# A change to a kernel

A Trainium2 kernel in Tile for eight cores. Each change is traced through the code before it is run; then its result is given, and at the end why.

## The inputs

From the reference program:

~~~python
D_MODEL = 1024
BATCH = 1
SEQ = 512
DEPTH = 2
GRID_W = 64
N_MIXERS = 2
NA_HEADS = 16
NA_HEAD_DIM = D_MODEL // NA_HEADS
NA_ROWS_MAX = 8
NA_KW = 16
NA_QB = 16
NA_KC = NA_QB + NA_KW
NEG_INF = -1e30
RW_HEAD = 64
RW_HEADS = D_MODEL // RW_HEAD
RW_DECAY_LORA = max(32, int(round(1.8 * D_MODEL ** 0.5 / 32)) * 32)
RW_ICLR_LORA = max(32, int(round(1.8 * D_MODEL ** 0.5 / 32)) * 32)
RW_GATE_LORA = max(32, int(round(0.6 * D_MODEL ** 0.8 / 32)) * 32)
RW_GN_EPS = 64e-5
D_FF = 2816
LN_EPS = 1e-5
DN_ALPHA = (2 * DEPTH) ** 0.25
DN_BETA = (8 * DEPTH) ** -0.25
kernel_name = "hybrid_natten_rwkv7_macaron_deepnorm"
_drawn_inputs = setup_float32
def setup_float32(seed: int = 0) -> dict:
    key = jax.random.key(0)
    ks = iter(jax.random.split(key, 32))
    D, F = D_MODEL, D_FF
    n_a = (DEPTH + 1) // 2
    n_b = DEPTH // 2
    nrm = lambda shape, s: jax.random.normal(next(ks), shape, jnp.float32) * s
    return {
        'x': nrm((BATCH, SEQ, D), 1.0),
        'ffn_w_in': nrm((DEPTH, 2, D, 2 * F), D ** -0.5),
        'ffn_w_out': nrm((DEPTH, 2, F, D), F ** -0.5 * DN_BETA),
        'ln_g': 1.0 + nrm((DEPTH, 3, D), 0.02),
        'ln_b': nrm((DEPTH, 3, D), 0.02),
        'na_w_qkv': nrm((n_a, D, 3 * D), D ** -0.5),
        'na_b_qkv': nrm((n_a, 3 * D), 0.02),
        'na_rpb': nrm((n_a, NA_HEADS, 2 * NA_ROWS_MAX - 1, 2 * NA_KW - 1), 0.02),
        'na_w_o': nrm((n_a, D, D), D ** -0.5 * DN_BETA),
        'na_b_o': nrm((n_a, D), 0.02),
        'rw_mix': jax.random.uniform(next(ks), (n_b, 6, D), jnp.float32),
        'rw_w_rkv': nrm((n_b, 3, D, D), D ** -0.5),
        'rw_w0': jax.random.uniform(next(ks), (n_b, 2, D), jnp.float32, -6.0, 0.0),
        'rw_w1': nrm((n_b, 2, D, RW_DECAY_LORA), D ** -0.5),
        'rw_w2': nrm((n_b, 2, RW_DECAY_LORA, D), 0.5 * RW_DECAY_LORA ** -0.5),
        'rw_a0': nrm((n_b, 2, D), 0.1),
        'rw_a1': nrm((n_b, 2, D, RW_ICLR_LORA), D ** -0.5),
        'rw_a2': nrm((n_b, 2, RW_ICLR_LORA, D), 0.5 * RW_ICLR_LORA ** -0.5),
        'rw_g1': nrm((n_b, D, RW_GATE_LORA), D ** -0.5),
        'rw_g2': nrm((n_b, RW_GATE_LORA, D), RW_GATE_LORA ** -0.5),
        'rw_k_k': 0.85 + nrm((n_b, D), 0.02),
        'rw_k_a': 1.0 + nrm((n_b, D), 0.02),
        'rw_r_k': nrm((n_b, RW_HEADS, RW_HEAD), 0.1),
        'rw_lnx_g': 1.0 + nrm((n_b, D), 0.02),
        'rw_lnx_b': nrm((n_b, D), 0.02),
        'rw_w_out': nrm((n_b, D, D), D ** -0.5 * DN_BETA),
    }
def setup_float32(seed=0):
    import zlib
    import numpy as np
    out = dict(_drawn_inputs(seed))
    spreads = {}
    factors = {'na_b_qkv': 6.971,
     'na_rpb': 33.338,
     'na_b_o': 3.519,
     'rw_w1': 8.0,
     'rw_w2': 8.0,
     'rw_a0': 7.185,
     'rw_k_k': 64.0,
     'rw_k_a': 8.0,
     'rw_lnx_g': 28.653,
     'rw_lnx_b': 27.211}
    for name, (base, spread) in spreads.items():
        noise = np.random.default_rng([zlib.crc32(name.encode()), seed]).standard_normal(out[name].shape)
        drawn = base * np.exp(spread * noise) if base else spread * noise
        out[name] = __import__('jax').numpy.asarray(drawn.astype(out[name].dtype))
    for name, factor in factors.items():
        out[name] = (out[name] * factor).astype(out[name].dtype)
    return out
def setup_inputs():
    return {k: jnp.asarray(v).astype(jnp.bfloat16) for k, v in setup_float32(0).items()}
~~~

## The kernel

This version passes the check below. Parts that the changes do not touch are left out, as marked.

~~~python
import math
from concourse import mybir
import concourse.bass as bass
BF = mybir.dt.bfloat16
F32 = mybir.dt.float32
ACT = mybir.ActivationFunctionType
ALU = mybir.AluOpType
AX = mybir.AxisListType
C8 = ("core_a", "core_b", "hbm")
G8 = [list(range(8))]
ALPHA = 4 ** 0.25
LN_EPS = 1e-5
# ... lines 13 to 32 left out
def kernel(tc, ins, outs):
# ... lines 34 to 36 left out
    with (
        tc.sbuf_pool(name="wt", bufs=1) as wp,
        tc.sbuf_pool(name="cst", bufs=1) as cp,
# ... lines 40 to 42 left out
    ):
        def bank(dt=F32, n=512):
            return pp.tile([128, n], dt, tag="ps", name="ps")
        flip = [0]
        def evac(o, i, eng=None):
            if eng is None:
                eng = "av"[flip[0] % 2]
                flip[0] += 1
            if eng == "v":
                nc.vector.tensor_copy(o, i)
            else:
                nc.scalar.copy(o, i)
# ... lines 55 to 60 left out
        def after_(i, after, why="order"):
            if after is not None:
                tc.add_manual_dep(i.ins, after.ins.name, SYNC, reason=why)
            return i
        def dma(o, i, after=None):
            return after_(nc.sync.dma_start(out=o, in_=i), after, "load order")
        wz = cp.tile([128, 512], BF, name="wz")
        nc.vector.memset(wz[:], 0.0)
        def warm(n, src=None):
            ps = bank()
            src = wz[:] if src is None else src
            for _ in range(n):
                nc.tensor.matmul(ps[:, 0:src.shape[-1]], wz[:, 0:128], src, start=True, stop=True)
        warm(6)
        ident_f = cp.tile([128, 128], F32, name="ident_f")
# ... lines 76 to 82 stand in the diff
        def load_win(l, s, after=None):
            src = ins["ffn_w_in"][l, s]
            w_in[l, s] = []
            for q in range(4):
                t = wp.tile([128, 2, 2, 352], BF, name=f"win{l}{s}{q}", tag=f"win{q}", bufs=2)
# ... lines 88 to 90 left out
        def load_wout(l, s, after=None):
            t = wp.tile([128, 3, 1024], BF, name=f"wout{l}{s}", tag="wout", bufs=2)
            dma(t[:, 0:2, :], ins["ffn_w_out"][l, s, 0:256, :].rearrange("(m p) n -> p m n", p=128), after)
            dma(t[0:96, 2, :], ins["ffn_w_out"][l, s, 256:352, :], after)
            w_out[l, s] = t
# ... lines 96 to 104 left out
        load_wout(0, 0)
# ... lines 106 to 117 left out
        rpb_row = cp.tile([1, 1008], BF, name="rpbrow")
        nc.gpsimd.memset(rpb_row[:], 0.0)
        rpb_d = nc.dram_tensor("rpb_pad", [1008], BF)
        vcr = cp.tile([9, 128], BF, name="vcr")
        def load_vcr(after):
            dma(vcr[0:2], ins["rw_w0"][0], after)
            dma(vcr[2:4], ins["rw_a0"][0], after)
            for i, nm in enumerate(["rw_k_k", "rw_k_a"]):
                dma(vcr[4 + i:5 + i], ins[nm][:, :], after)
            dma(vcr[6:7], ins["rw_r_k"].rearrange("a h n -> a (h n)"), after)
            for i, nm in enumerate(["rw_lnx_g", "rw_lnx_b"]):
                dma(vcr[7 + i:8 + i], ins[nm][:, :], after)
# ... lines 130 to 132 left out
        xo = op1.tile([128, 8, 2, 32], F32, name="xo")
        def x_half(h):
            for t in (2 * h, 2 * h + 1):
                ps = bank(BF, 1024)
                pv = ps[:].rearrange("p (j t) -> p j t", j=8)
                for j in range(8):
                    nc.tensor.transpose(pv[:, j, :], xin[t][:, j * 128:(j + 1) * 128], ident[:])
                r0 = (t % 2) * 4
                for jj in range(2):
# ... lines 142 to 148 stand in the diff
        nc.gpsimd.memset(ones_d[:], 1.0 / 1024)
        lnf = cp.tile([128, 2, 2, 3, 8], F32, name="lnf")
        mxf = cp.tile([128, 59], F32, name="mxf")
        vf = cp.tile([128, 9], F32, name="vf")
        def setup_rows():
            ps = bank(BF, 1024)
            nc.tensor.transpose(ps[:, 0:96], lnr[:], ident[0:96, 0:96])
            nc.tensor.transpose(ps[:, 128:187], mxr[:], ident[0:59, 0:59])
            nc.vector.tensor_copy(lnf[:].rearrange("p a b c j -> p (a b c j)"), ps[:, 0:96])
            nc.vector.tensor_copy(mxf[:], ps[:, 128:187])
        def setup_rows2():
            ps = bank(BF, 1024)
            nc.tensor.transpose(ps[:, 0:9], vcr[:], ident[0:9, 0:9])
            nc.vector.tensor_copy(vf[:], ps[:, 0:9])
        def rsqrt(v, shape, pool, nm):
            I32 = mybir.dt.int32
            a, b, c = 0.37518978, -1.25150762, 1.8763188
            y = pool.tile(shape, F32, name=nm + "y", tag=nm + "y")
            t = pool.tile(shape, F32, name=nm + "t", tag=nm + "t")
            nc.vector.tensor_scalar(y[:].bitcast(I32), v[:].bitcast(I32), -0.5, float(0x5F3759DF), op0=ALU.mult, op1=ALU.add)
            nc.vector.scalar_tensor_tensor(t[:], y[:], math.sqrt(a), y[:], op0=ALU.mult, op1=ALU.mult)
            nc.vector.tensor_tensor(t[:], t[:], v[:], ALU.mult)
# ... lines 171 to 186 stand in the diff
            nc.scalar.activation(zz[:, :, 1, :], z[:], ACT.Square)
            nc.vector.tensor_copy(zz[:, :, 0, :], z[:])
            return z, zz
        def ln_b(l, s, state, h, xbf):
            with tc.high_priority(offset=150):
                return ln_b_(l, s, state, h, xbf)
        def ln_b_(l, s, state, h, xbf):
            T = 32
            z, zz = state
            xr = xo[:, :, h, :]
            st = bank()
            for j in range(8):
                nc.tensor.matmul(st[:, 0:2 * T], ones_d[:], zz[:, j].rearrange("p a t -> p (a t)"), start=(j == 0), stop=(j == 7))
# ... lines 200 to 202 left out
            nc.scalar.activation(m2[:], st[:, 0:T], ACT.Square)
            nc.scalar.copy(mu[:], st[:, 0:T])
            nc.vector.scalar_tensor_tensor(v[:], m2[:], -1.0, st[:, T:2 * T], op0=ALU.mult, op1=ALU.add)
            nc.vector.tensor_scalar(v[:], v[:], 0.0, LN_EPS, op0=ALU.max, op1=ALU.add)
            gb = lnf[:, 0, l, s, :].rearrange("p (j o) -> p j o", o=1).to_broadcast([128, 8, T])
            bb = lnf[:, 1, l, s, :].rearrange("p (j o) -> p j o", o=1).to_broadcast([128, 8, T])
            nc.gpsimd.tensor_tensor(z[:], z[:], mu[:].rearrange("p (o t) -> p o t", o=1).to_broadcast([128, 8, T]), ALU.subtract)
# ... lines 210 to 212 left out
            nc.vector.tensor_tensor(t[:], z[:], rstd[:].rearrange("p (o t) -> p o t", o=1).to_broadcast([128, 8, T]), ALU.mult)
            nc.vector.tensor_tensor(xbf, t[:], bb, ALU.add)
            def update():
                b2 = lnb2[:] if (l, s) == (0, 0) else lnf[:, 1, l, s, :]
                nc.gpsimd.tensor_tensor(xr, t[:], b2.rearrange("p (j o) -> p j o", o=1).to_broadcast([128, 8, T]), ALU.add)
# ... lines 218 to 231 left out
        def fill(n, after):
            for _ in range(min(n, len(fills))):
                after_(fills.pop(0)(), after)
        marks = {}
        class Ffn:
            def __init__(self, l, s, final=None):
                self.l, self.s, self.final = l, s, final
                self.hT, self.recv, self.st, self.xs = {}, {}, {}, [None, None]
            def mm(self, ps, m, u, j, h, x):
# ... lines 241 to 243 left out
                marks.setdefault(("in", self.l, self.s, h), i)
                self.last = i
            def act(self, m, pg, pu, h):
# ... lines 247 to 250 left out
                nc.scalar.activation(th[0:fn], pg[0:fn, 0:256], ACT.Tanh, scale=0.5)
                nc.vector.scalar_tensor_tensor(th[0:fn], th[0:fn], 1.0, pg[0:fn, 0:256], op0=ALU.add, op1=ALU.mult)
                nc.vector.tensor_tensor(self.hT[h][0:fn, m, :], th[0:fn], pu[0:fn, 256:512], ALU.mult)
                if (self.l, self.s) in ((0, 1), (1, 0)):
                    fill(4, self.last)
                    if h == 1 and (m == 0 or (self.l, m) == (0, 1)):
                        for _ in range(2):
                            after_(fills_v.pop(0)(), self.last)
            def s1(self, h, x, ms=(0, 1, 2), mid=None):
                for m in ms:
                    ps = bank()
                    for u in range(2):
                        for j in range(8):
                            self.mm(ps, m, u, j, h, x)
                            if (u, j) == (1, 0) and m == ms[-1] and mid is not None:
                                after_(self.last, marks["sum", self.l, self.s, 0])
                        if u == 0 and m == ms[-1] and mid is not None:
                            mid()
                    self.act(m, ps, ps, h)
            def s1_first(self, x):
                pss = [[bank(), bank()] for m in range(3)]
# ... lines 272 to 278 left out
            def s2(self, h):
                wo, hT = w_out[self.l, self.s], self.hT[h]
                part = fp.tile([128, 8, 8, 32], BF, name="part", tag="part")
                pss = [bank() for _ in range(4)]
# ... lines 283 to 291 left out
                for jp in range(4):
                    ps = pss[jp]
                    for m in range(3):
                        mm(2 * jp + 1, m)
                    evac(part[:, :, jp * 2:jp * 2 + 2, :].rearrange("p s j t -> p j s t"),
                         ps[:].rearrange("p (j s t) -> p j s t", j=2, s=8))
                self.recv[h] = fp.tile([128, 8, 256], BF, name="recv", tag="recv")
# ... lines 299 to 312 stand in the diff
                upd = ln_b(l, 0 if s == 0 else 2, self.st[h], h, xbf[:])
                if self.final is None:
                    self.xs[h] = gather_x(h, xbf[:].rearrange("p j t -> p (j t)"))
                    upd()
                    return
                self.xs[h] = xbf
            def s4(self, h, after=None):
                xbf = self.xs[h]
                ot = self.final.tile([32, 1024], BF, name="ot", tag="ot", bufs=2)
                for q in range(2):
                    ps = bank(BF, 1024)
                    for j in range(4):
                        nc.tensor.transpose(ps[0:32, j * 128:(j + 1) * 128], xbf[:, q * 4 + j, :], ident[:])
                    evac(ot[:, q * 512:(q + 1) * 512], ps[0:32, 0:512], "va"[q])
                og = self.final.tile([32, 8, 1024], BF, name="og", tag="og", bufs=2)
                all_gather(og[:], ot[:])
# ... lines 329 to 341 stand in the diff
            x = gather_x(h, xbf[:].rearrange("p j t -> p (j t)"))
            upd()
            return x
        def own_proj(l, wmat, orv, loads=None):
            st = own_a(wmat, orv[:, 0], 0, ("own" + str(l), 0))
            if loads is not None:
                loads()
            x0 = own_b(l, st, 0)
            st1 = own_a(wmat, orv[:, 1], 1)
            warm(7, st[1][:].rearrange("p j a t -> p (j a t)"))
# ... lines 352 to 356 left out
        bqf = cp.tile([128, 3], F32, name="bqf")
        lnb2 = cp.tile([128, 8], F32, name="lnb2")
# ... lines 359 to 371 left out
        def att_masks():
# ... lines 373 to 377 left out
            nc.vector.tensor_scalar(cif[:], cif[:], -1.0, 15.0, op0=ALU.mult, op1=ALU.add)
# ... lines 379 to 384 left out
            nc.gpsimd.tensor_tensor(flip_id[:], flips[0][:], flips[1][:], ALU.add)
# ... lines 386 to 389 left out
            for n in range(4):
                qs = at1.tile([128, 1], F32, name=f"qs{n}")
                nc.vector.tensor_scalar(qs[:], cif[:], float(16 * n - 8), 0.0, op0=ALU.add, op1=ALU.max)
                nc.vector.tensor_scalar(qs[:], qs[:], 48.0, float(-KC0[n]), op0=ALU.min, op1=ALU.add)
# ... lines 394 to 398 left out
                nc.vector.tensor_tensor(msk[:, n, :], m1[:], d[:], ALU.add)
        def att_bias():
            for n in range(4):
                off = KC0[n] - 16 * n + 16
                for hf in range(2):
                    src = bass.AP(tensor=rpb_x[hf][:].tensor, offset=rpb_x[hf][:, off:off + 1].offset, ap=[list(rpb_x[hf][:].ap[0]), [31, 8], [1, 32]])
                    after_(nc.vector.tensor_tensor(bt[:, hf, n], src, msk[:, n:n + 1, :].to_broadcast([128, 8, 32]), ALU.add), marks["qkv", 0])
# ... lines 406 to 408 left out
        def att_qkv(h, x, us=(1, 2, 0)):
            if True:
                for u in us:
                    ps = bank()
                    for j in range(8):
                        i = nc.tensor.matmul(ps[:, 0:256].rearrange("p (r t) -> p r t", r=8), w_qkv[:, j, u, :], x[:, :, j, :],
                                             start=(j == 0), stop=(j == 7))
                        marks.setdefault(("qkv", h), i)
                    if u == 0:
                        for e in range(2):
                            pe = slice(e * 64, e * 64 + 64)
                            nc.scalar.activation(qbd[pe, h * 4:h * 4 + 4, e, :].rearrange("p n (r c) -> p n r c", r=4),
                                                 ps[pe, 0:256].rearrange("p (r n c) -> p n r c", r=4, n=4), ACT.Identity,
                                                 bias=bqf[pe, 0:1], scale=0.125)
                    elif u == 1:
                        nc.vector.tensor_scalar(kT[:, h * 256:(h + 1) * 256], ps[:, 0:256], bqf[:, 1:2], None, op0=ALU.add)
                    else:
                        for n in range(4):
                            src = ps[:, 0:256].rearrange("p (r c) -> p r c", r=4)[:, :, KC0[n]:KC0[n] + 32]
                            if n % 2 == 0:
                                nc.vector.tensor_scalar(vT[:, n, h], src, bqf[:, 2:3], None, op0=ALU.add)
                            else:
                                nc.scalar.activation(vT[:, n, h], src, ACT.Identity, bias=bqf[:, 2:3], scale=1.0)
        vw = at1.tile([128, 4, 2, 128], BF, name="vw")
        def att_v(kt):
            vps = bank(BF, 1024)
            for n in range(4):
                nc.tensor.transpose(vps[:, n * 128:(n + 1) * 128], vT[:, n, kt].rearrange("p r c -> p (r c)"), ident[:])
            evac(vw[:, :, kt, :], vps[:, 0:512].rearrange("p (n c) -> p n c", n=4), "v")
# ... lines 438 to 443 stand in the diff
                for nn in range(2):
                    n = np_ * 2 + nn
                    sv = sp[:, nn * 256:(nn + 1) * 256]
                    nc.tensor.matmul(sv, flip_id[:], bt[:, hf, n].rearrange("p r c -> p (r c)"), start=True, stop=False)
# ... lines 448 to 453 stand in the diff
                P = op1.tile([128, 2, 256], BF, name=f"P{t}")
                for nn in range(2):
                    nc.scalar.activation(P[:, nn], sp[:, nn * 256:(nn + 1) * 256], ACT.Exp, bias=nm[:, nn:nn + 1], scale=1.0,
# ... lines 457 to 466 stand in the diff
                P, rs = Ps[t], rss[t]
                nc.vector.reciprocal(rs[:], rs[:])
                tp = bank(BF, 1024)
                for nn in range(2):
                    nc.vector.tensor_scalar(P[:, nn], P[:, nn], rs[:, nn:nn + 1], None, op0=ALU.mult)
                    for kt in range(2):
# ... lines 473 to 479 stand in the diff
                        for e in range(2):
                            nc.tensor.matmul(opss[hf][e * 64:e * 64 + 64, n * 64:(n + 1) * 64], vw[:, n, kt, e * 64:e * 64 + 64],
                                             pT[:, nn * 2 + kt, e * 64:e * 64 + 64], start=(kt == 0), stop=(kt == 1))
                if np_ == 1:
# ... lines 484 to 498 stand in the diff
            return ps
        def mm_heads(o, lhsT, rhs, first=True):
            for e in HS:
                nc.tensor.matmul(o(e), lhsT(e), rhs(e), start=first, stop=True, skip_group_check=not first)
        zmark = [None]
        def zero_bank():
            ps = bank()
            zmark[0] = nc.tensor.matmul(ps[:], ident[:], zeros[:], start=True, stop=True, skip_group_check=True)
            return ps
        def c8(t):
            return t[:].rearrange("p (c t) -> p c t", t=64)
        def rwkv(f10, xbf_own, op1):
            pg1, pre = open_pool("rwpre", 1)
            xg = f10.xs
            ss = [fp.tile([128, 8, 8, 32], BF, name=f"ss{h}", tag="part") for h in range(2)]
            e31 = pre.tile([128, 17, 8], BF, name="e31")
            e0 = pre.tile([128, 17, 8], BF, name="e0")
            nc.gpsimd.memset(e31[:, 0, :], 0.0)
            nc.gpsimd.memset(e0[:, 16, :], 0.0)
            xxo = pre.tile([128, 2, 8, 32], BF, name="xxo")
            xso = pre.tile([128, 2, 8, 2], BF, name="xso")
            xsi = pre.tile([128, 2, 8, 30], BF, name="xsi")
# ... lines 521 to 523 left out
            def own_edges():
                for h in range(2):
                    nc.vector.tensor_tensor(xso[:, h, :, 0], xbf_own[:, h, :, 1], e31[:, bass.ds(pid + 8 * h, 1), :].rearrange("p o j -> p (o j)"), ALU.add)
                    nc.vector.tensor_tensor(xso[:, h, :, 1], xbf_own[:, h, :, 30], e0[:, bass.ds(pid + 8 * h + 1, 1), :].rearrange("p o j -> p (o j)"), ALU.add)
# ... lines 528 to 530 left out
            def shift_in(h, after=None):
                x, s = xg[h], ss[h]
                after_(nc.vector.tensor_tensor(s[:, 0:6, :, 1:31], x[:, 0:6, :, 0:30], x[:, 0:6, :, 2:32], ALU.add), after)
                nc.gpsimd.tensor_tensor(s[:, 6:8, :, 1:31], x[:, 6:8, :, 0:30], x[:, 6:8, :, 2:32], ALU.add)
                nc.vector.tensor_tensor(s[:, :, :, 0], e31[:, h * 8:h * 8 + 8, :], x[:, :, :, 1], ALU.add)
            def shift_out(h, r0, r1):
                x, s = xg[h], ss[h]
                nc.vector.tensor_tensor(s[:, r0:r1, :, 31], x[:, r0:r1, :, 30], e0[:, h * 8 + r0 + 1:h * 8 + r1 + 1, :], ALU.add)
            acc = {}
            def part(u, src, w, h, r0=0, r1=8, after=None):
                for j in range(8):
                    i = nc.tensor.matmul(acc[u][:, h * 256 + r0 * 32:h * 256 + r1 * 32].rearrange("p (r t) -> p r t", r=r1 - r0), w[:, u, j, :],
                                         src[h][:, r0:r1, j, :], start=False, stop=True, skip_group_check=True)
                    if j == 0:
                        after_(i, after)
# ... lines 546 to 549 left out
            def lora1(w, src, after=None):
                for m in range(4):
                    mn = 128 if m < 3 else 32
                    o = hp[0:mn, m * 64:(m + 1) * 64].rearrange("p (h t) -> p h t", h=2)
                    for j in range(8):
                        i = nc.tensor.matmul(o, w[:, j, m * 128:m * 128 + mn], src[:, :, j, :], start=False, stop=True, skip_group_check=True)
                        if m == 0 and j == 0:
                            after_(i, after)
# ... lines 558 to 565 left out
            part(2, xg, w_rkv, 0, after=marks["sum", 1, 0, 1])
            for u in (1, 0, 2):
                last = part(u, ss, rkv2, 0, 0, 7, after=marks["sum", 1, 0, 1])
            lora1(lw, xbf_own)
            for h in range(2):
                nc.vector.tensor_tensor(xsi[:, h], xbf_own[:, h, :, 0:30], xbf_own[:, h, :, 2:32], ALU.add)
# ... lines 572 to 575 left out
            hid = pre.tile([128, 4, 64], BF, name="hid")
            nc.gpsimd.memset(hid[:, 3, :], 0.0)
            sgt = pre.tile([128, 2, 64], F32, name="sgt")
            nc.scalar.activation(hid[:, 0, :], hp[:, 0:64], ACT.Tanh)
            nc.scalar.activation(sgt[:, 0, :], hp[:, 128:192], ACT.Tanh, scale=0.5)
            nc.scalar.activation(sgt[0:32, 1, :], hp[0:32, 192:256], ACT.Tanh, scale=0.5)
            nc.scalar.copy(hid[:, 1, :], hp[:, 64:128])
            nc.vector.tensor_scalar(hid[:, 2, :], sgt[:, 0, :], 0.5, 0.5, op0=ALU.mult, op1=ALU.add)
            nc.vector.tensor_scalar(hid[0:32, 3, :], sgt[0:32, 1, :], 0.5, 0.5, op0=ALU.mult, op1=ALU.add)
            ha = pre.tile([128, 8, 4, 2, 32], BF, name="ha")
# ... lines 586 to 594 left out
            kb = pre.tile([128, 512], BF, name="kb")
            ksq = pre.tile([128, 512], BF, name="ksq")
            nc.scalar.activation(ksq[:], acc[1][:], ACT.Square, scale=vf[:, 4:5])
            nps = bank()
            for i in range(4):
                nc.tensor.matmul(nps[:, i * 2:i * 2 + 2], ksq[:, i * 128:(i + 1) * 128], hsel[:], start=True, stop=True)
            sn = pre.tile([128, 8], F32, name="sn")
            nc.vector.tensor_scalar(sn[:], nps[:, 0:8], 1e-24, None, op0=ALU.max)
            rn8 = rsqrt(sn, [128, 8], pre, "kkn")
            lam = [pre.tile([128, 512], F32, name=f"lam{z}", tag=f"lam{z}") for z in range(2)]
            cum = [pre.tile([128, 512], F32, name=f"cum{z}") for z in range(2)]
            ta = [pre.tile([128, 512], BF, name=f"ta{z}") for z in range(2)]
            for z in range(2):
                ps = bank()
                nc.tensor.matmul(ps[:].rearrange("p (h r t) -> p h r t", h=2, r=8), w2z[:, z, :], hv[:, 0], start=True, stop=True)
                nc.scalar.activation(lam[z][:], ps[:], ACT.Tanh, bias=vh[:, z:z + 1], scale=0.5)
                (nc.vector, nc.gpsimd)[z].tensor_scalar(lam[z][:], lam[z][:], 1.0, -0.5 * DECAY_C, op0=ALU.add, op1=ALU.mult)
# ... lines 612 to 618 stand in the diff
                nc.scalar.activation(ta[z][:], ps[:], ACT.Tanh, bias=vh[:, 2 + z:3 + z], scale=0.5)
                nc.scalar.activation(ta[z][:], ta[z][:], ACT.Identity, bias=mhalf[:, 0:1], scale=-0.5)
            kkn = pre.tile([128, 512], BF, name="kkn")
            for u in (0, 2):
                if u == 2:
# ... lines 624 to 626 left out
            def tr64(src, rhs=None):
                if rhs is not None:
                    ps = bank()
                    for c in range(8):
                        mm_heads(lambda e: ps[e, c * 64:(c + 1) * 64], lambda e: src[e, c, :], lambda e: rhs[e, e])
                    return c8(ps)
                tp = bank(BF, 1024)
                for c in range(8):
                    for e in HS:
                        nc.tensor.transpose(tp[e, c * 64:(c + 1) * 64], src[e, c, :], ident[e, e])
                return tp[:, 0:512].rearrange("p (c d) -> p c d", c=8)
# ... lines 638 to 645 left out
            Ltx = [[op1.tile([128, 8, 64], BF, name=f"Lt{z}{q}") for q in range(2)] for z in range(2)]
            Xx = [[op1.tile([128, 8, 64], BF, name=f"X{z}{q}") for q in range(2)] for z in range(2)]
            Dt = op1.tile([128, 2, 8], F32, name="Dt")
            kz = [pre.tile([128, 512], BF, name=f"kz{z}") for z in range(2)]
            Ep = [pre.tile([128, 8, 66], BF, name=f"Ep{z}") for z in range(2)]
            En = [pre.tile([128, 8, 66], BF, name=f"En{z}") for z in range(2)]
            for z in range(2):
                nc.gpsimd.memset(Ep[z][:, :, 0:1], 1.0)
                nc.gpsimd.memset(En[z][:, :, 0:1], 1.0)
            lo, hi = slice(0, 64), slice(1, 65)
# ... lines 656 to 669 stand in the diff
                for c in range(8):
                    mm_heads(lambda e: ps[e, c * 64:(c + 1) * 64], lambda e: ar[z][e, c, 0, :], lambda e: bk[z][e, 0, c, :])
                nc.vector.tensor_tensor(Lx[z][0][:], c8(ps), mkl[:, z:z + 1, :].to_broadcast([128, 8, 64]), ALU.mult)
# ... lines 673 to 679 stand in the diff
                for z in range(2):
                    Lc, Lt = Lx[z][a], Ltx[z][a]
                    p1 = bank()
                    for c in range(8):
                        mm_heads(lambda e: p1[e, c * 64:(c + 1) * 64], lambda e: Lt[e, c, :], lambda e: Lc[e, c, :])
                    evac(Lx[z][b][:], c8(p1), "a")
                    if lev < 4:
                        p2 = bank()
                        for c in range(8):
                            mm_heads(lambda e: p2[e, c * 64:(c + 1) * 64], lambda e: Lc[e, c, :], lambda e: Lt[e, c, :])
                        evac(Ltx[z][b][:], c8(p2), "av"[z])
                for z in range(2):
                    p3 = bank()
                    for c in range(8):
                        mm_heads(lambda e: p3[e, c * 64:(c + 1) * 64], lambda e: Lx[z][b][e, c, :], lambda e: Xx[z][a][e, c, :])
                    nc.vector.tensor_tensor(Xx[z][b][:], c8(p3), Xx[z][a][:], ALU.add)
            rb = pre.tile([128, 512], BF, name="rb")
            nc.scalar.copy(rb[:], acc[0][:])
            vb = pre.tile([128, 512], BF, name="vb")
# ... lines 699 to 706 stand in the diff
            gps = bank()
            gv = gps[:].rearrange("p (h r t) -> p h r t", h=2, r=8)
            nc.tensor.matmul(gv, g2[:, 0, :], hv[:, 2], start=True, stop=False)
            nc.tensor.matmul(gv, g2[0:32, 1, :], hv[0:32, 3], start=False, stop=True)
            gb = pre.tile([128, 512], BF, name="gb")
            ga = op1.tile([128, 512], BF, name="ga")
            nc.scalar.copy(gb[:], gps[:])
            nc.gpsimd.tensor_scalar(ga[:], gb[:], vf[:, 7:8], None, op0=ALU.mult)
            bps = bank()
            nc.tensor.matmul(bps[:], bdrk[:], rks[:], start=True, stop=True)
            bon = pre.tile([128, 512], F32, name="bon", tag="lam0")
            gbb = op1.tile([128, 512], F32, name="gbb")
            bsb = pre.tile([128, 512], F32, name="bsb")
            nc.scalar.copy(bsb[:], bps[:])
            nc.gpsimd.tensor_tensor(bon[:], bsb[:], vb[:], ALU.mult)
            nc.gpsimd.tensor_scalar(bon[:], bon[:], vf[:, 8:9], None, op0=ALU.add)
            nc.gpsimd.tensor_tensor(gbb[:], bon[:], gb[:], ALU.mult)
            vt = op1.tile([128, 8, 64], BF, name="vt")
            evac(vt[:], tr64(c8(vb), cen), "a")
            for z in range(2):
                nc.scalar.activation(Dt[:, z, :].rearrange("p (c o) -> p c o", o=1), c8(cum[z])[:, :, 63:64], ACT.Exp)
                nc.vector.tensor_tensor(bk[z][:, 1], c8(kz[z]), b_d[z], ALU.mult)
                nc.vector.tensor_tensor(ar[z][:, :, 1, :], c8(rb), r_d[z], ALU.mult)
                for cc in range(2):
                    ps = bank()
# ... lines 732 to 734 left out
                    nc.vector.tensor_tensor(Mk[z][:, cc * 4:cc * 4 + 4].rearrange("p c a t -> p c (a t)"),
                                            ps[:].rearrange("p (c t) -> p c t", c=4),
                                            mk[:, z:z + 1].rearrange("p o a t -> p o (a t)").to_broadcast([128, 4, 128]), ALU.mult)
                evac(yx[z][:, :, 1, :], tr64(ar[z][:, :, 0, :]), "a")
                ps = bank()
                for c in range(8):
                    mm_heads(lambda e: ps[e, c * 64:(c + 1) * 64], lambda e: Mk[z][e, c, 0, :], lambda e: vt[e, c, :])
                evac(yx[z][:, :, 0, :], c8(ps), "a")
                ps = bank()
                for c in range(8):
                    mm_heads(lambda e: ps[e, c * 64:(c + 1) * 64], lambda e: bk[z][e, 0, c, :], lambda e: ar[z][e, c, 1, :])
                nc.vector.tensor_tensor(Rb[z][:], c8(ps), mk[:, z, 1:2, :].to_broadcast([128, 8, 64]), ALU.mult)
                evac(bt_[z][:], tr64(bk[z][:, 0]), "v")
                evac(kt_[z][:], tr64(bk[z][:, 1]), "a")
# ... lines 749 to 755 left out
            for z in range(2):
                zb[z] = zero_bank()
                marks.setdefault("inv", zmark[0])
                for c in range(8):
                    mm_heads(lambda e: zb[z][e, c * 64:(c + 1) * 64], lambda e: kt_[z][e, c, :], lambda e: vt[e, c, :], first=False)
            load_win(1, 1, marks["inv"])
            load_wout(1, 1, marks["inv"])
# ... lines 763 to 766 left out
            for z in range(2):
                for cc in range(2):
                    ps = bank()
# ... lines 770 to 772 left out
                    evac(gh[z][:, cc * 4:cc * 4 + 4].rearrange("p c a d -> p (c a d)"), ps[:], "av"[cc])
            for z in range(2):
                ps = bank()
                nc.tensor.matmul(ps[:].rearrange("p (c d) -> p c d", d=64), ident[:], idr[:], start=True, stop=True, skip_group_check=True)
                for c in range(8):
                    mm_heads(lambda e: ps[e, c * 64:(c + 1) * 64], lambda e: gh[z][e, c, 1, :], lambda e: bt_[z][e, c, :], first=False)
                evac(ph[z][:], c8(ps), "a")
                for c in range(8):
                    mm_heads(lambda e: zb[z][e, c * 64:(c + 1) * 64], lambda e: bt_[z][e, c, :], lambda e: gh[z][e, c, 0, :], first=False)
            for z in range(2):
                ps = bank()
                nc.tensor.matmul(ps[:].rearrange("p (c t) -> p c t", c=8), ident[:], ar[z][:, :, 1, :], start=True, stop=True, skip_group_check=True)
                for c in range(8):
                    mm_heads(lambda e: ps[e, c * 64:(c + 1) * 64], lambda e: gh[z][e, c, 1, :], lambda e: Rb[z][e, c, :], first=False)
                evac(qT[z][:], ps[:], "a")
# ... lines 788 to 803 left out
            orv = op1.tile([128, 2, 8, 32], BF, name="orv2")
            y2 = inv.tile([128, 512], BF, name="y2")
            st = bank()
            for h in range(2):
                nc.scalar.activation(y2[:, h * 256:(h + 1) * 256], yp[:, h * 256:(h + 1) * 256], ACT.Square)
                for i in (2 * h, 2 * h + 1):
                    nc.tensor.matmul(st[:, i * 2:i * 2 + 2], y2[:, i * 128:(i + 1) * 128], hsel64[:], start=True, stop=True)
            warm(4, y2[:])
            v = inv.tile([128, 8], F32, name="gv")
            nc.vector.tensor_scalar(v[:], st[:, 0:8], GN_EPS, None, op0=ALU.add)
            rr = rsqrt(v, [128, 8], inv, "gn")
            yg = inv.tile([128, 512], F32, name="yg")
            rs_c = to_channels(rr[:], inv, "grs", 4)
            for h in range(2):
                sl = slice(h * 256, (h + 1) * 256)
                after_(nc.vector.tensor_tensor(yg[:, sl], yp[:, sl], ga[:, sl], ALU.mult), marks["grs"])
            ob = inv.tile([128, 2, 8, 32], BF, name="ob2")
            for h in range(2):
                sl = slice(h * 256, (h + 1) * 256)
                nc.vector.tensor_tensor(yg[:, sl], yg[:, sl], rs_c[:, sl], ALU.mult)
                nc.vector.tensor_tensor(ob[:, h].rearrange("p s t -> p (s t)"), yg[:, sl], gbb[:, sl], ALU.add)
                all_to_all(orv[:, h], ob[:, h])
            close_pool(ig2)
            close_pool(ig1)
            return own_proj(1, rw_wo, orv)
# ... lines 829 to 835 left out
        rwp = wp
        w_rkv = rwp.tile([128, 3, 8, 128], BF, name="wrkv")
        lw = rwp.tile([128, 8, 416], BF, name="lw")
        rkv2 = rwp.tile([128, 3, 8, 128], BF, name="wrkv2")
        lw2 = rwp.tile([128, 8, 416], BF, name="lw2")
        w2z = rwp.tile([128, 2, 128], BF, name="w2z")
# ... lines 842 to 849 stand in the diff
                dma(lw[:, :, z * 64:z * 64 + 64], ins["rw_w1"][0, z].rearrange("(j p) n -> p j n", p=128), after)
                dma(lw[:, :, 128 + z * 64:128 + z * 64 + 64], ins["rw_a1"][0, z].rearrange("(j p) n -> p j n", p=128), after)
            dma(lw[:, :, 256:416], ins["rw_g1"][0].rearrange("(j p) n -> p j n", p=128), after)
            for z in range(2):
                dma(w2z[z * 64:z * 64 + 64, z, :], ins["rw_w2"][0, z], after)
# ... lines 855 to 857 left out
        def mix_w(w, w2, mi, mix):
            def scale(j):
                return lambda: nc.scalar.activation(w2[:, j], w[:, j], ACT.Identity, scale=mix[:, mi * 8 + j:mi * 8 + j + 1])
            return [scale(j) for j in range(8)]
        def less_w(u, j):
            return lambda: nc.vector.scalar_tensor_tensor(w_rkv[:, u, j:j + 4], rkv2[:, u, j:j + 4], -2.0, w_rkv[:, u, j:j + 4], op0=ALU.mult, op1=ALU.add)
# ... lines 864 to 868 left out
        hself = rwp.tile([128, 2], F32, name="hself")
        hsel = rwp.tile([128, 2], BF, name="hsel")
        hsel64 = rwp.tile([128, 2], BF, name="hsel64")
        vh = rwp.tile([128, 4], F32, name="vh")
        ka = rwp.tile([128, 2], F32, name="ka")
        bdf = rwp.tile([128, 128], F32, name="bdf")
        bd1 = rwp.tile([128, 128], BF, name="bd1")
        bd64 = rwp.tile([128, 128], BF, name="bd64")
        bdrk = rwp.tile([128, 128], BF, name="bdrk")
        mk = rwp.tile([128, 2, 2, 64], BF, name="mk")
# ... lines 879 to 886 stand in the diff
        zeros = rwp.tile([128, 512], BF, name="zeros")
        def rwkv_consts():
            nc.gpsimd.memset(w2z[:], 0.0)
            nc.gpsimd.memset(a2z[:], 0.0)
            nc.gpsimd.memset(hself[:], 0.0)
# ... lines 892 to 895 left out
            nc.gpsimd.tensor_scalar(vh[:], vf[:, 0:4], 0.5, None, op0=ALU.mult)
            nc.gpsimd.tensor_scalar(ka[:, 0:1], vf[:, 5:6], -1.0, None, op0=ALU.mult)
            nc.gpsimd.tensor_scalar(ka[:, 1:2], vf[:, 5:6], -1.0, 1.0, op0=ALU.mult, op1=ALU.add)
# ... lines 899 to 903 left out
            nc.gpsimd.tensor_scalar(bdrk[:], bdf[:], vf[:, 6:7], None, op0=ALU.mult)
            mf = rwp.tile([128, 128], BF, name="mf")
            for z in range(2):
                sg = 1 if z == 0 else -1
                for q in range(3):
# ... lines 909 to 912 left out
                        nc.gpsimd.affine_select(mf[:], bd1[:], pattern=[[-sg, 128]], compare_op=ALU.is_ge, fill=0.0,
                                                base=-1, channel_multiplier=sg)
                    for e in HS:
                        nc.gpsimd.tensor_copy(mk[e, z, q, :] if q < 2 else mkl[e, z, :], mf[e, e])
            for e in HS:
# ... lines 918 to 928 stand in the diff
        def setup_b():
            nc.gpsimd.tensor_copy(bqf[:], mxf[:, 56:59])
            nc.gpsimd.tensor_scalar(mixh[:], mxf[:, 0:48], 0.5, None, op0=ALU.mult)
            nc.gpsimd.tensor_scalar(bqf[:, 0:1], bqf[:, 0:1], 0.125, None, op0=ALU.mult)
            nc.gpsimd.tensor_scalar(lnb2[:], mxf[:, 48:56], 1.0 / ALPHA, None, op0=ALU.mult)
            nc.gpsimd.tensor_tensor(lnb2[:], lnb2[:], lnf[:, 1, 0, 0, :], ALU.add)
# ... lines 935 to 943 left out
        load_win(0, 1, marks["sum", 0, 0, 0])
        f.s3b(0)
        f.s2(1)
        att_qkv(0, f.xs[0], (1,))
        f.s3a(1)
        att_qkv(0, f.xs[0], (2,))
        f.s3b(1)
# ... lines 951 to 964 stand in the diff
        close_pool(attg1)
        close_pool(xin_pool)
        own = wp.tile([128, 2, 8, 32], BF, name="ownbf")
        f = Ffn(0, 1)
        f.s1(0, xs[0])
        load_wout(1, 0, marks["in", 0, 1, 0])
# ... lines 971 to 975 left out
        load_lora(marks["sum", 0, 1, 0])
# ... lines 977 to 987 left out
        rwo(0, marks["in", 1, 0, 0])
# ... lines 989 to 991 left out
        rwo(1, marks["sum", 1, 0, 0])
# ... lines 993 to 1002 left out
        f.s1(1, xs[1], (2,))
        f.s3b(0)
        f.s2(1)
        warm(12, f.hT[1][:, 0:2, :].rearrange("p m t -> p (m t)"))
# ... lines 1007 to 1013 stand in the diff
~~~

## The check

Each version is built for the chip and then run in the instruction-level simulator with its race detector on. The run must end, and the outputs must be finite and agree with the reference within bounds. A version can fail by a data race, a semaphore race, a deadlock, NaN or inf, wrong values, a read of memory that it has not written, or a refusal by the build. The simulator fills memory that was never written with NaN and refuses most reads of bytes that still belong to an earlier tile. Tile gives a tile its slot at its first write; tiles of one tag take their slots in the order in which the code first writes them, while other ready work may be reordered; a deadlock over slots is found when the kernel is built.

## Change 1, to the kernel above

~~~diff
--- before.py
+++ after.py
@@ -76,7 +76,6 @@
         nc.gpsimd.memset(ident_f[:], 1.0)
         nc.gpsimd.affine_select(ident_f[:], ident_f[:], pattern=[[-1, 128]], compare_op=ALU.is_equal,
                                 fill=0.0, base=0, channel_multiplier=1)
-        ident_a = cp.tile([128, 128], F32, name="ident_a")
         ident = cp.tile([128, 128], BF, name="ident")
         nc.gpsimd.tensor_copy(ident[:], ident_f[:])
         w_in, w_out = {}, {}
@@ -142,7 +141,6 @@
                     evac(xg[h][:, r0:r0 + 4, jj * 4:jj * 4 + 4, :].rearrange("p r j t -> p j r t"),
                          ps[:].rearrange("p (j r t) -> p j r t", j=8, r=4)[:, jj * 4:jj * 4 + 4])
             nc.gpsimd.tensor_copy(xo[:, :, h, :], xg[h][:, bass.ds(pid, 1), :, :].rearrange("p o j t -> p (o j) t"))
-        nc.gpsimd.tensor_scalar(ident_a[:], ident_f[:], ALPHA, None, op0=ALU.mult)
         i025 = cp.tile([128, 128], BF, name="i025")
         nc.gpsimd.tensor_scalar(i025[:], ident_f[:], 0.25, None, op0=ALU.mult)
         ones_d = cp.tile([128, 128], BF, name="ones_d")
@@ -171,16 +169,7 @@
             nc.vector.scalar_tensor_tensor(t[:], t[:], b / math.sqrt(a), t[:], op0=ALU.add, op1=ALU.mult)
             nc.vector.scalar_tensor_tensor(y[:], t[:], c, y[:], op0=ALU.add, op1=ALU.mult)
             return y
-        def residual(zps, h):
-            nc.tensor.matmul(zps.rearrange("p (j t) -> p j t", j=8), ident_a[:], xo[:, :, h, :], start=True, stop=True, skip_group_check=True)
-        def ln_a(zps, h, res=False):
-            if res:
-                z = ap.tile([128, 8, 32], F32, name="lnz", tag="lnz")
-                zz = ap.tile([128, 8, 2, 32], BF, name="lnzz", tag="lnzz")
-                nc.scalar.activation(zz[:, :, 1, :], zps, ACT.Square)
-                nc.vector.tensor_copy(zz[:, :, 0, :], zps)
-                nc.scalar.copy(z[:], zps)
-                return z, zz
+        def ln_a(zps, h):
             z = ap.tile([128, 8, 32], F32, name="lnz", tag="lnz")
             nc.vector.scalar_tensor_tensor(z[:], xo[:, :, h, :], ALPHA, zps, op0=ALU.mult, op1=ALU.add)
             zz = ap.tile([128, 8, 2, 32], BF, name="lnzz", tag="lnzz")
@@ -299,14 +288,10 @@
                 all_to_all(self.recv[h][:], part[:].rearrange("p s j t -> p s (j t)"))
             def s3a(self, h):
                 zp = bank()
-                res = h == 1 and (self.l, self.s) != (0, 1)
-                if res:
-                    residual(zp[:, 0:256], h)
                 for r in range(8):
-                    i = nc.tensor.matmul(zp[:, 0:256], i025[:], self.recv[h][:, r, :], start=(r == 0 and not res), stop=(r == 7),
-                                         skip_group_check=res)
+                    i = nc.tensor.matmul(zp[:, 0:256], i025[:], self.recv[h][:, r, :], start=(r == 0), stop=(r == 7))
                     marks.setdefault(("sum", self.l, self.s, h), i)
-                self.st[h] = ln_a(zp[:, 0:256].rearrange("p (j t) -> p j t", j=8), h, res)
+                self.st[h] = ln_a(zp[:, 0:256].rearrange("p (j t) -> p j t", j=8), h)
             def s3b(self, h):
                 l, s = self.l, self.s
                 xbf = fp.tile([128, 8, 32], BF, name="xbf", tag="xbf") if (l, s) != (1, 0) else own[:, h]
@@ -329,13 +314,12 @@
                 dma(out[0, h * 256:(h + 1) * 256, :].rearrange("(r t) d -> t r d", r=8), og[:], after)
         def own_a(wmat, orv, h, mark=None):
             zp = bank()
-            residual(zp[:, 0:256], h)
             for j in range(8):
                 for r in range(8):
                     i = nc.tensor.matmul(zp[:, j * 32:(j + 1) * 32], wmat[:, r, j * 128:(j + 1) * 128], orv[:, r, :],
-                                         start=False, stop=(r == 7), skip_group_check=True)
+                                         start=(r == 0), stop=(r == 7))
                     marks.setdefault(mark, i)
-            return ln_a(zp[:, 0:256].rearrange("p (j t) -> p j t", j=8), h, True)
+            return ln_a(zp[:, 0:256].rearrange("p (j t) -> p j t", j=8), h)
         def own_b(l, st, h):
             xbf = fp.tile([128, 8, 32], BF, name="xbf", tag="xbf")
             upd = ln_b(l, 1, st, h, xbf[:])
@@ -438,6 +422,8 @@
         def att_core(op1, ap):
             k4 = kT[:].rearrange("p (r c) -> p r c", c=64)
             sps, Ps, rss = [], [], []
+            orv = op1.tile([128, 2, 8, 32], BF, name="orv")
+            opss = []
             for t in range(4):
                 hf, np_ = t // 2, t % 2
                 sp = bank()
@@ -448,6 +434,8 @@
                     nc.tensor.matmul(sv.rearrange("p (r c) -> p r c", c=32), qbd[:, hf * 4 + n].rearrange("p e q -> p (e q)"),
                                      k4[:, :, KC0[n]:KC0[n] + 32], start=False, stop=True)
                 sps.append(sp)
+            def soft(t):
+                sp = sps[t]
                 nm = op1.tile([128, 2], F32, name=f"nm{t}")
                 nc.vector.tensor_reduce(nm[:], sp[:].rearrange("p (n k) -> p n k", n=2), axis=AX.X, op=ALU.max, negate=True)
                 rs = op1.tile([128, 2], F32, name=f"rs{t}")
@@ -457,10 +445,7 @@
                                          accum_out=rs[:, nn:nn + 1])
                 Ps.append(P)
                 rss.append(rs)
-            att_v(1)
-            orv = op1.tile([128, 2, 8, 32], BF, name="orv")
-            opss = []
-            for t in range(4):
+            def values(t):
                 hf, np_ = t // 2, t % 2
                 if np_ == 0:
                     opss.append(bank())
@@ -473,7 +458,7 @@
                         i = nn * 2 + kt
                         nc.tensor.transpose(tp[:, i * 128:(i + 1) * 128], P[:, nn, kt * 128:(kt + 1) * 128], ident[:])
                 pT = op1.tile([128, 4, 128], BF, name=f"pT{t}")
-                evac(pT[:], tp[:, 0:512].rearrange("p (i q) -> p i q", i=4), "vvaa"[t])
+                evac(pT[:], tp[:, 0:512].rearrange("p (i q) -> p i q", i=4), "vvva"[t])
                 for nn in range(2):
                     n = np_ * 2 + nn
                     for kt in range(2):
@@ -484,15 +469,20 @@
                     ob = ap.tile([128, 256], BF, name="ob", tag="ob")
                     evac(ob[:].rearrange("p (r n c) -> p n r c", r=4, n=4), opss[hf][:, 0:256].rearrange("p (n r c) -> p n r c", n=4, r=4), "v")
                     all_to_all(orv[:, hf], ob[:].rearrange("p (s t) -> p s t", s=8))
+            soft(0)
+            soft(1)
+            values(0)
+            att_v(1)
+            values(1)
+            soft(2)
+            soft(3)
+            values(2)
+            values(3)
             return orv
         HS = (slice(0, 64), slice(64, 128))
-        def to_channels(tok, pool, nm, n, scale=None):
+        def to_channels(tok, pool, nm, n):
             w = pool.tile([128, n, 2, 64], BF, name=nm + "w", tag=nm + "w")
-            b = tok.rearrange("p (i h o) -> p i h o", h=2, o=1).to_broadcast([128, n, 2, 64])
-            if scale is None:
-                marks[nm] = nc.vector.tensor_copy(w[:], b)
-            else:
-                marks[nm] = nc.vector.tensor_tensor(w[:], b, scale[:].rearrange("p (o h c) -> p o h c", o=1, h=2).to_broadcast([128, n, 2, 64]), ALU.mult)
+            marks[nm] = nc.vector.tensor_copy(w[:], tok.rearrange("p (i h o) -> p i h o", h=2, o=1).to_broadcast([128, n, 2, 64]))
             ps = bank()
             for i in range(n):
                 nc.tensor.matmul(ps[:, i * 128:(i + 1) * 128], w[:, i].rearrange("p h c -> p (h c)"), ident[:], start=True, stop=True)
@@ -612,7 +602,7 @@
                 if z == 0:
                     nc.scalar.copy(kb[:], acc[1][:])
             nc.vector.tensor_tensor_scan(cum[0][:], cmask[:].rearrange("p c t -> p (c t)"), lam[0][:], 0.0, op0=ALU.mult, op1=ALU.add)
-            rn = to_channels(rn8[:], pre, "rn", 4, nkr)
+            rn = to_channels(rn8[:], pre, "rn", 4)
             for z in range(2):
                 ps = bank()
                 l2 = nc.tensor.matmul(ps[:].rearrange("p (h r t) -> p h r t", h=2, r=8), a2z[:, z, :], hv[:, 1], start=True, stop=True)
@@ -656,14 +646,14 @@
             a_d = [Ep[0][:, :, lo], En[1][:, :, hi]]
             r_d = [Ep[0][:, :, hi], En[1][:, :, lo]]
             b_d = [En[0][:, :, hi], Ep[1][:, :, lo]]
-            nc.vector.tensor_tensor(kkn[:], rn[:], kb[:], ALU.mult)
+            nc.vector.scalar_tensor_tensor(kkn[:], rn[:], nkk[:, 0:1], kb[:], op0=ALU.mult, op1=ALU.mult)
             for z in range(2):
                 if z == 1:
                     nc.vector.tensor_tensor_scan(cum[1][:], cmask[:].rearrange("p c t -> p (c t)"), lam[1][:], 0.0, op0=ALU.mult, op1=ALU.add)
                 for t, sgn in ((Ep[z], 1.0), (En[z], -1.0)) if z == 0 else ((En[z], -1.0), (Ep[z], 1.0)):
                     nc.scalar.activation(t[:, :, 1:65], c8(cum[z]), ACT.Exp, scale=sgn)
                 ba = pre.tile([128, 512], BF, name=f"ba{z}")
-                nc.vector.tensor_tensor(ba[:], ta[z][:], kkn[:], ALU.mult)
+                (nc.vector, nc.gpsimd)[z].tensor_tensor(ba[:], ta[z][:], kkn[:], ALU.mult)
                 nc.vector.tensor_tensor(ar[z][:, :, 0, :], c8(kkn), a_d[z], ALU.mult)
                 nc.vector.tensor_tensor(bk[z][:, 0], c8(ba), b_d[z], ALU.mult)
                 ps = bank()
@@ -673,7 +663,7 @@
                 ps = bank()
                 for c in range(8):
                     mm_heads(lambda e: ps[e, c * 64:(c + 1) * 64], lambda e: bk[z][e, 0, c, :], lambda e: ar[z][e, c, 0, :])
-                nc.vector.tensor_tensor(Ltx[z][0][:], c8(ps), mk[:, z, 0:1, :].to_broadcast([128, 8, 64]), ALU.mult)
+                lt1 = nc.vector.tensor_tensor(Ltx[z][0][:], c8(ps), mk[:, z, 0:1, :].to_broadcast([128, 8, 64]), ALU.mult)
                 nc.gpsimd.tensor_tensor(Xx[z][0][:], Ltx[z][0][:], idc[:].rearrange("p (o t) -> p o t", o=1).to_broadcast([128, 8, 64]), ALU.add)
             for lev in range(5):
                 a, b = lev % 2, (lev + 1) % 2
@@ -699,8 +689,8 @@
             nc.scalar.copy(vb[:], acc[2][:])
             for z in range(2):
                 fz = pre.tile([128, 512], BF, name=f"fz{z}")
-                nc.vector.tensor_scalar(fz[:], ta[z][:], ka[:, 0:1], ka[:, 1:2], op0=ALU.mult, op1=ALU.add)
-                nc.vector.tensor_tensor(kz[z][:], fz[:], kb[:], ALU.mult)
+                nc.gpsimd.tensor_scalar(fz[:], ta[z][:], ka[:, 0:1], ka[:, 1:2], op0=ALU.mult, op1=ALU.add)
+                after_(nc.vector.tensor_tensor(kz[z][:], fz[:], kb[:], ALU.mult), lt1)
             rks = pre.tile([128, 512], BF, name="rks")
             nc.gpsimd.tensor_tensor(rks[:], kz[0][:], kz[1][:], ALU.add)
             nc.gpsimd.tensor_tensor(rks[:], rks[:], rb[:], ALU.mult)
@@ -842,8 +832,8 @@
         a2z = rwp.tile([128, 2, 128], BF, name="a2z")
         g2 = rwp.tile([128, 2, 128], BF, name="g2")
         mixh = rwp.tile([128, 48], F32, name="mixh")
-        def load_rkv(after):
-            for u in (1, 0, 2):
+        def load_rkv(after, us):
+            for u in us:
                 dma(w_rkv[:, u], ins["rw_w_rkv"][0, u].rearrange("(j p) n -> p j n", p=128), after)
         def load_lora(after):
             for z in range(2):
@@ -879,8 +869,7 @@
         mkl = rwp.tile([128, 2, 64], BF, name="mkl")
         idc = rwp.tile([128, 64], BF, name="idc")
         idr = rwp.tile([128, 8, 64], BF, name="idr")
-        nkb = rwp.tile([128, 128], BF, name="nkb")
-        nkr = rwp.tile([128, 128], F32, name="nkr")
+        nkk = rwp.tile([128, 1], F32, name="nkk")
         mhalf = rwp.tile([128, 1], F32, name="mhalf")
         cen = rwp.tile([128, 128], BF, name="cen")
         cmask = rwp.tile([128, 8, 64], BF, name="cmask")
@@ -918,11 +907,8 @@
                 nc.gpsimd.tensor_copy(idc[e, :], ident[e, e])
             nc.gpsimd.tensor_copy(idr[:], idc[:].rearrange("p (o t) -> p o t", o=1).to_broadcast([128, 8, 64]))
             nc.gpsimd.tensor_tensor(cen[:], ident[:], bd64[:], ALU.subtract)
-            nc.gpsimd.tensor_scalar(nkb[:], ones_d[:], vf[:, 4:5], -1024.0, op0=ALU.mult, op1=ALU.mult)
             nc.gpsimd.memset(mhalf[:], -0.5)
-            ps = bank()
-            nc.tensor.matmul(ps[:, 0:128], nkb[:], ident[:], start=True, stop=True)
-            nc.vector.tensor_copy(nkr[:], ps[:, 0:128])
+            nc.gpsimd.tensor_scalar(nkk[:], vf[:, 4:5], -1.0, None, op0=ALU.mult)
             nc.gpsimd.memset(cmask[:], 1.0)
             nc.gpsimd.memset(cmask[:, :, 0:1], 0.0)
             nc.gpsimd.memset(zeros[:], 0.0)
@@ -951,14 +937,15 @@
         att_bias()
         att_qkv(0, f.xs[0], (0,))
         warm(34, kT[:, 0:256])
-        load_wout(0, 1, marks["qkv", 0])
-        load_rkv(marks["sum", 0, 0, 1])
+        load_wout(0, 1, marks["sum", 0, 0, 1])
+        load_rkv(marks["sum", 0, 0, 1], (1,))
         att_v(0)
         att_qkv(1, f.xs[1], (1, 0, 2))
         w_o = wp.tile([128, 8, 1024], BF, name="w_o", tag="wo", bufs=1)
         for q in range(2):
             dma(w_o[:, q * 4:q * 4 + 4], ins["na_w_o"][0, q * 512:(q + 1) * 512].rearrange("(r p) n -> p r n", p=128), marks["qkv", 1])
         load_vcr(marks["qkv", 1])
+        load_rkv(marks["qkv", 1], (0, 2))
         orv = att_core(at1, at2)
         xs = own_proj(0, w_o, orv, lambda: load_win(1, 0, marks["own0", 0]))
         close_pool(attg2)
@@ -1007,7 +994,7 @@
         f.s3a(1)
         f.s4(0, marks["sum", 1, 1, 1])
         f.s3b(1)
-        warm(14, f.st[1][1][:].rearrange("p j a t -> p (j a t)"))
+        warm(8, f.st[1][1][:].rearrange("p j a t -> p (j a t)"))
         f.s4(1)
         close_pool(fg)
         close_pool(fpg)
~~~

### Trace

1. The hunks in order.
 - a, b: `ident_a` (SBUF, F32) and its fill are removed.
 - c: `residual` is removed, and `ln_a` keeps only its `scalar_tensor_tensor` path with `xo` and `zps`.
 - d: `s3a` opens its PSUM group with `start=(r == 0)`.
 - e: `own_a` opens one group per `j` with `start=(r == 0)`, on columns `j*32:(j+1)*32` of one bank.
 - f, g, h, i, j: `att_core` is cut into `soft(t)` and `values(t)`, `att_v(1)` moves, and the evacuation engine of t=2 changes to Vector.
 - j also: `to_channels` loses `scale`.
 - k, l: `rn` is unscaled; `kkn` uses `nkk[:, 0:1]`; `ba` for z=1 goes to GpSimd.
 - m, n: `lt1` is recorded; `fz` goes to GpSimd; `kz` gets an edge from `lt1`.
 - o, p, q: `load_rkv` takes `us`; `nkb` and `nkr` give way to `nkk` [128,1].
 - r, s: load marks move, and the last `warm` falls from 14 to 8.

2. Hunks a to d. Does any printed reader of `ident_a` or caller of `residual` remain? The two calls, in `s3a` and `own_a`, are both deleted. `s3a` now runs r=0 with start, r=1 to 6 without, r=7 with stop, all on `zp[:, 0:256]`: one group of eight. `ln_a` then does `z[:], xo[:, :, h, :], ALPHA, zps`, with one PSUM tensor and one SBUF tensor on Vector. The Trainium skill's PSUM page allows at most one PSUM tensor input, so the form is legal. The sum is ALPHA*xo + zps, which is what the identity matmul added. Value and operands agree.

3. Hunk e. Does a start in group j=1 destroy group j=0? For j=0, r runs 0 to 7 on columns 0:32; then j=1, r=0 starts on 32:64; the last is j=7 on 224:256. A start clears bits over the whole bank but leaves data (the Trainium skill, PSUM), and in the written order group j=0 has had its eighth matmul before j=1 starts. Column 0:32 is not accumulated into again. The groups are sequential, so each sum survives.

4. Hunks f to j: the attention. The score loop for t=0..3 still writes four banks `sp` and appends them to `sps`. `soft(0)` and `soft(1)` read `sps[0]` and `sps[1]`, and append to `Ps` and `rss` at indices 0 and 1, so `Ps[t], rss[t]` in `values(0)` and `values(1)` exist. `soft(2)`, `soft(3)` precede `values(2)`, `values(3)`. The lists are consistent, and `opss` gets entry 0 at t=0 and entry 1 at t=2.

5. What does `values(0)` read? With t=0, hf=0 and np_=0. It normalises `P`, transposes for nn=0,1 and kt=0,1 into `tp`, and evacuates to `pT`. Then for nn=0: n=0, kt=0: `vw[:, n, kt, e * 64:e * 64 + 64]` is `vw[:, 0, 0, ...]`, against `pT[:, 0, ...]`, start. Next kt=1: `vw[:, 0, 1, ...]` against `pT[:, 1, ...]`, stop. For nn=1: n=1 with `vw[:, 1, 0]` and `vw[:, 1, 1]`. So both kt halves are read already at t=0; `hf` chooses queries, not keys.

6. Who has written `vw[:, :, 1, :]` by then? The writer is `evac(vw[:, :, kt, :], ...)` in `att_v(kt)`. The printed calls are `att_v(0)` in the main body, before `att_qkv(1, ...)`, and `att_v(1)`. Before the change, `att_v(1)` stood ahead of the values loop. Now the order is `soft(0)`, `soft(1)`, `values(0)`, `att_v(1)`, `values(1)`. `att_v(0)` fills only `vw[:, :, 0, :]`: 4 n × 128 columns at kt=0. No memset of `vw` is printed beside `vw = at1.tile([128, 4, 2, 128], BF, name="vw")`, which is followed at once by `def att_v(kt)`.

7. Could scheduling rescue it? Tile derives dependences from the traced order. The reads by the `values(0)` matmuls come first and the write by `att_v(1)` second, on the same bytes, so the edge is write-after-read: the evacuation waits for the matmuls. Reordering of ready work cannot move the write ahead. The accesses are therefore ordered, and this is not a race; the order itself is wrong. The tile already has its slot from `att_v(0)`, so the matmul is issued with a real address and no wait for kt=1. The stationary operand holds bytes no one has written for this tile: NaN fill, or the bytes of an earlier tile in that place. `vw` is a single tile allocated once, so there is no previous trip of this tile to leave good data. Finding: an unwritten read at `values(0)`, n=0, kt=1.

8. Bank slots in the same region. While `values(0)` runs, live banks are sp2, sp3, the `opss[0]` bank and `tp`; then `vps` for `att_v(1)`. Before the change all four `sp` banks were likewise written before any `soft` work freed one. The count of `pp` buffers is in omitted lines; nothing printed makes a cycle.

9. Hunks j to l: `nkk`. The old `nkr` was `nkb` transposed by the identity: -kk of channel c in column c. Now `to_channels` moves the plain `rn8` to channel partitions, and `kkn` is rn × nkk × kb with -kk per partition. The product is the same. `rn` is a PSUM bank, `kb` and `nkk` SBUF: one PSUM tensor. `nkk` is written in `rwkv_consts` from `vf[:, 4:5]`, in the function that already reads `vf` for `vh` and `ka`.

10. `ba` z=1 on GpSimd reads `ta[1]` and `kkn`, both SBUF pre-pool tiles; `fz` reads `ta` and `ka`, SBUF too. GpSimd's ban on PSUM is not touched. `lt1` is the z=1 Vector product, traced before the `kz` ops, so the added edge points forward and closes no cycle.

11. Loads. `marks["sum", 0, 0, 1]` is set by `f.s3a(1)`, ahead of `load_wout(0, 1, ...)`. `marks["qkv", 1]` is set by `att_qkv(1, ...)`, ahead of `load_rkv(..., (0, 2))`. The three u values 1, 0, 2 are all still loaded. The shorter `warm` only drops dummy matmuls.

12. Weighing. The residual, `nkk` and load changes hold up on the printed code. The fault is the placement of `att_v(1)` after `values(0)`: certain on every schedule, as the dependence tracker preserves the wrong order. It is met at the attention core, before any output. NaN in the output would be its consequence if the bytes carry the fill, so the unwritten read itself ranks first. The forecast is a read of memory never written.

Verdict before the run: it reads memory that it has not written, or goes out of bounds (chance of passing: 3 in 100).

### Result

The version read memory that it had not written, or went out of bounds.

~~~text
concourse.bass_interp.WorkerFailure: Worker process crashed during simulation: 1 (exit code 1), 2 (exit code 1), 3 (exit code 1), 4 (exit code 1), 5 (exit code 1), 6 (exit code 1), 7 (exit code 1), 8 (exit code 1)
Worker 1 raised RuntimeError: Attempt to read data for sbuf tensor vw_195 (id: 38) accessed memory that's uninitialized
(The other workers' errors are in this exception's `raised`, and on stderr.)
~~~

## Trying a fix

Steps 6 and 7 found this fault: the message names `vw_195`, the tile `vw`, as uninitialized when worker 1 reads it, which fits `values(0)` reading its kt=1 half ahead of `att_v(1)`. The call has to stand before `values(0)`; after `soft(1)` keeps the new interleaving.

~~~diff
--- before.py
+++ after.py
@@ -472,6 +472,6 @@
             soft(0)
             soft(1)
+            att_v(1)
             values(0)
-            att_v(1)
             values(1)
             soft(2)
~~~

Both halves of `vw` are now written before the first value matmul, and `vT` for kt=1 is complete since `att_qkv(1, ...)`. The bank `vps` is taken while the four `sp` banks are live; two of them are drained by `soft(0)` and `soft(1)`, and the kernel before the change needed no fewer. The remaining risk is a second fault in the load marks, the `lt1` edge or the numbers, hidden so far by the crash. Chance of passing: 88 in 100.

The patched version passed the check.

The pass confirms that writing both halves of `vw` before `values(0)` cures the fault; the patched version was not run on a chip. It gives up only the place of `att_v(1)` between two value steps. The forecast's "needed no fewer" is false: the kernel before the change traced each softmax right after its `sps.append(sp)`, so in written order a score bank could be freed before the next was taken.

## Why change 1 failed

Tile takes dependences from the traced order, so a write traced after a read waits for it and cannot supply its bytes. This rests on the code's order plus the message. Before the change, `att_v(1)` stood ahead of the whole values loop. A chip would be harmed too (not run): the matmul would multiply whatever bytes lie there into the attention output for hf=0, n=0 and 1.

The trace in hindsight. The forecast was right. Steps 5 to 7 decided it.

One step is false. Step 8 says "Before the change all four `sp` banks were likewise written before any `soft` work freed one". In the kernel before the change the `tensor_reduce` and the `Exp` of each t stood in the same loop body, right after `sps.append(sp)`, so the softmax of t=0 was traced before the bank of t=1 was taken. Only after the change, in the failing and the patched version, are all four score banks written first. The verdict does not rest on this step.

Step 8 left the `pp` buffer count open, its lines being omitted. The failing version reached the simulator, so its bank order builds. The pass of the patched version shows that its own bank order and the changes of steps 2, 3, 9, 10 and 11 are together acceptable to the check.

To carry over. When a producer call is moved later in the traced order, list every index of the shared tile that the calls now ahead of it read, here both kt halves of `vw` in `values(0)`, and confirm each was written by something traced earlier.
